# A change to a kernel

A Trainium2 kernel in Tile. Each change is traced through the code before it is run; then its result is given, and at the end why.

## The inputs

From the reference program:

~~~python
D_MODEL = 1024
BATCH = 1
SEQ = 1024
DEPTH = 2
GRID_W = 64
CTX_LEN = 256
N_MIXERS = 2
EPS = 1e-6
D_RNN = 1024
RG_BLOCKS = 8
RG_BLOCK = D_RNN // RG_BLOCKS
CONV_W = 4
CONV_LEFT = 2
RG_C = 8.0
DA_HEADS = 8
DA_HEAD_DIM = D_MODEL // DA_HEADS // 2
ROPE_THETA = 10000.0
Q_BLOCK = 128
N_EXPERTS = 32
N_GROUPS = 4
EXPERTS_PER_GROUP = N_EXPERTS // N_GROUPS
TOP_K = 2
D_EXPERT = 512
MOE_BLOCK = 128
kernel_name = 'hybrid_rglru_diffattn_groupmoe_block'
_drawn_inputs = setup_inputs
def setup_inputs(seed: int = 0) -> dict:
    key = jax.random.key(seed)
    ks = iter(jax.random.split(key, 40))
    f32 = jnp.float32
    nrm = lambda shape, sc: jax.random.normal(next(ks), shape, f32) * sc
    n_rg = (DEPTH + N_MIXERS - 1) // N_MIXERS
    n_da = DEPTH // N_MIXERS
    D = D_MODEL
    a8 = jax.random.uniform(next(ks), (n_rg, 2, D_RNN), f32, 0.9, 0.999)
    p = a8 ** (1.0 / RG_C)
    rg_lambda = jnp.log(p) - jnp.log1p(-p)
    return {
        'x': nrm((BATCH, SEQ, D), 1.0),
        'c': nrm((BATCH, D), 1.0),
        'ctx': nrm((BATCH, CTX_LEN, D), 1.0),
        'c_ctx': nrm((D,), 1.0),
        'w_mod': nrm((DEPTH, D, 6 * D), 0.5 * D ** -0.5),
        'b_mod': nrm((DEPTH, 6 * D), 0.02),
        'norm1_g': 1.0 + nrm((DEPTH, D), 0.05),
        'norm2_g': 1.0 + nrm((DEPTH, D), 0.05),
        'rg_w_in': nrm((n_rg, D, 2 * D_RNN), D ** -0.5),
        'rg_conv_w': nrm((n_rg, CONV_W, D_RNN), CONV_W ** -0.5),
        'rg_conv_b': nrm((n_rg, D_RNN), 0.02),
        'rg_gate_a_w': nrm((n_rg, 2, RG_BLOCKS, RG_BLOCK, RG_BLOCK), RG_BLOCK ** -0.5),
        'rg_gate_a_b': nrm((n_rg, 2, D_RNN), 0.02),
        'rg_gate_x_w': nrm((n_rg, 2, RG_BLOCKS, RG_BLOCK, RG_BLOCK), RG_BLOCK ** -0.5),
        'rg_gate_x_b': nrm((n_rg, 2, D_RNN), 0.02),
        'rg_lambda': rg_lambda,
        'rg_w_out': nrm((n_rg, D_RNN, D), D_RNN ** -0.5),
        'da_w_qkv': nrm((n_da, D, 3 * D), D ** -0.5),
        'da_lambda': nrm((n_da, 4, DA_HEAD_DIM), 0.1),
        'da_subln_g': 1.0 + nrm((n_da, 2 * DA_HEAD_DIM), 0.05),
        'da_w_o': nrm((n_da, D, D), D ** -0.5),
        'router_w': nrm((D, N_EXPERTS), D ** -0.5),
        'router_bias': nrm((N_EXPERTS,), 0.01),
        'moe_w_gate': nrm((DEPTH, N_EXPERTS, D, D_EXPERT), D ** -0.5),
        'moe_w_up': nrm((DEPTH, N_EXPERTS, D, D_EXPERT), D ** -0.5),
        'moe_w_down': nrm((DEPTH, N_EXPERTS, D_EXPERT, D), D_EXPERT ** -0.5),
        'final_g': 1.0 + nrm((D,), 0.05),
    }
def setup_inputs(seed=0):
    import zlib
    import numpy as np
    out = dict(_drawn_inputs(seed))
    spreads = {}
    factors = {'rg_gate_a_b': 6.961, 'rg_gate_x_b': 4.724, 'da_subln_g': 4.146}
    for name, (base, spread) in spreads.items():
        noise = np.random.default_rng([zlib.crc32(name.encode()), seed]).standard_normal(out[name].shape)
        drawn = base * np.exp(spread * noise) if base else spread * noise
        out[name] = __import__('jax').numpy.asarray(drawn.astype(out[name].dtype))
    for name, factor in factors.items():
        out[name] = (out[name] * factor).astype(out[name].dtype)
    return out
~~~

## The kernel

This version passes the check below. Parts that the changes do not touch are left out, as marked.

~~~python
import math
from contextlib import ExitStack
import numpy as np
import concourse.bass as bass
import concourse.tile as tile
from concourse import mybir
from concourse._compat import with_exitstack
from concourse.masks import make_identity
F32 = mybir.dt.float32
F32R = mybir.dt.float32r
I32 = mybir.dt.int32
AF = mybir.ActivationFunctionType
OP = mybir.AluOpType
AX = mybir.AxisListType
PSUM = bass.MemoryType.PSUM
DRAM = bass.MemoryType.DRAM
P = 128
D = 1024
KD = D // P
S = 1024
C = 256
T = S + C
E = 32
F = 512
KF = F // P
NB = 8
UL = 2 + C + 2 + S + 1
UO = UL - 3
XO = C + 2
EPS = 1e-6
BIG = 1.0e30
HEADS = 8
HD = 64
LAMBDA_INIT = 0.8 - 0.6 * math.exp(-0.3)
# ... lines 35 to 40 stand in the diff
def mm3(nc, ps, lh, ll, rh, rl, start, stop):
    nc.tensor.matmul(ps, lh, rh, start=start, stop=False)
    nc.tensor.matmul(ps, ll, rh, start=False, stop=False)
    nc.tensor.matmul(ps, lh, rl, start=False, stop=stop)
@with_exitstack
def model(ctx, tc, A, out, dbg=None, stop=None):
    nc = tc.nc
    dbg = dbg or {}
    ctx.enter_context(tc.manual_schedule())
    def pool(name, bufs=1, side=None, space=None):
        kw = {}
        if space is not None:
            kw["space"] = space
        if side is not None:
            kw["side"] = side
        return tc.alloc_tile_pool(name=name, bufs=bufs, reuse_waits="tile" if space is not DRAM else "pool", **kw)
    dram = pool("dram", space=DRAM)
    modd = [dram.tile([2, 6 * D], F32, name=f"modd{l}") for l in range(2)]
    hsyd = dram.tile([D, T], F32, name="hsyd")
    xd = dram.tile([T, D], F32, name="xd")
    xe = dram.tile([S, D], F32, name="xe")
    od = dram.tile([S, D], F32, name="od")
    h2d = [dram.tile([T, D], F32, name="h2d0"), dram.tile([S, D], F32, name="h2d1")]
    yd = [dram.tile([2 * T, D], F32, name="yd0"), dram.tile([2 * S, D], F32, name="yd1")]
    slotd = [dram.tile([E * T, 3], I32, name="slotd0"), dram.tile([E * S, 3], I32, name="slotd1")]
    const = pool("const")
    ident = const.tile([P, P], F32, name="ident")
    make_identity(nc, ident)
    epst = const.tile([P, 1], F32, name="epst")
    nc.vector.memset(epst, EPS)
    vec = const.tile([P, 120], F32, name="vec")
    cs = const.tile([P, KD, 32], F32, name="cs")
    nc.vector.memset(cs, 0.0)
    crg = const.tile([P, 16], F32, name="crg")
    crn = const.tile([P, 16], F32, name="crn")
    htp = pool("ht", side="right")
    hth = htp.tile([P, KD, T], F32R, name="hth")
    htl = htp.tile([P, KD, T], F32R, name="htl")
    modp = pool("modp")
    rawp = pool("rawp")
    wsp = pool("wsp")
    pb = pool("pb")
    psA = pool("psA", space=PSUM)
    vrow = pb.tile([120, P], F32, name="vrow")
    empty = pb.tile([P, E * T // P, 3], I32, name="empty")
    nc.gpsimd.memset(empty[:, :, 0:2], OOB)
    nc.gpsimd.memset(empty[:, :, 2:3], 0)
    for l, n in ((0, T), (1, S)):
        nc.gpsimd.dma_start(slotd[l].rearrange("(p r) c -> p (r c)", p=P),
                            empty[:, 0:E * n // P, :].rearrange("p r c -> p (r c)"))
    nc.sync.dma_start(vrow[88:96, :], A["c"].rearrange("o (j p) -> (o j) p", p=P))
    nc.sync.dma_start(vrow[96:104, :], A["c_ctx"].rearrange("(j p) -> j p", p=P))
    nc.sync.dma_start(vrow[0:32, :], A["rg_conv_w"][0].rearrange("k (b p) -> (k b) p", p=P))
    nc.sync.dma_start(vrow[32:40, :], A["rg_conv_b"].rearrange("o (b p) -> (o b) p", p=P))
    nc.sync.dma_start(vrow[40:56, :], A["rg_gate_a_b"][0].rearrange("d (b p) -> (d b) p", p=P))
    nc.sync.dma_start(vrow[56:72, :], A["rg_gate_x_b"][0].rearrange("d (b p) -> (d b) p", p=P))
    nc.sync.dma_start(vrow[104:120, :], A["norm1_g"].rearrange("l (j p) -> (l j) p", p=P))
    nc.sync.dma_start(vrow[72:88, :], A["rg_lambda"][0].rearrange("d (b p) -> (d b) p", p=P))
    def mod_load(l, r, j):
        res = []
        for h in range(2):
            wm = modp.tile([P, 1024], F32, name="wm", bufs=4)
            c0 = r * 2048 + h * 1024
            nc.sync.dma_start(wm, A["w_mod"][l].rearrange("(j p) n -> p j n", p=P)[:, j, c0:c0 + 1024])
            res.append(wm)
        return res
    bmod = modp.tile([P, 512], F32, name="bmod")
    nc.vector.memset(bmod, 0.0)
    def mod_bias(l, r):
        for v in range(2):
            for g in range(4):
                nc.sync.dma_start(bmod[32 * g + v:32 * g + v + 1, :],
                                  A["b_mod"][l:l + 1, r * 2048 + g * 512:r * 2048 + (g + 1) * 512])
# ... lines 114 to 124 left out
    def mod_cols(l, mt, ps):
        for cc in range(4):
            nc.tensor.transpose(ps[:, cc * P:(cc + 1) * P], mt[:, cc * P:(cc + 1) * P], ident)
# ... lines 128 to 132 left out
    def mod_steps(l, r, pspool, tag, bufs=1):
        mod_bias(l, r)
        ps = pspool.tile([P, 512], F32, name="mps", tag=tag, bufs=bufs)
# ... lines 136 to 147 left out
    def rsqrt_mean(pl, dst, sums, n, tag="rs", width=D):
# ... lines 149 to 158 left out
    nc.tensor.transpose(vps[:, :120], vrow, ident[:120, :120])
# ... lines 160 to 163 left out
    for _ in mod_steps(0, 0, psA, "mod", 2):
# ... lines 165 to 171 left out
    nc.scalar.activation(t0, t0, AF.Exp, scale=-1.0)
# ... lines 173 to 185 left out
    def src_tok(t):
        return A["ctx"][0, t * P:(t + 1) * P, :] if t < 2 else A["x"][0, (t - 2) * P:(t - 1) * P, :]
    def bcast_mod(dst, l, v, ch, n=D):
        nc.sync.dma_start(dst, modd[l][v, ch * D:ch * D + n].partition_broadcast(P))
    def mod_rows(pl, l, v, ch_shift, ch_scale, gname, tag, gt=None):
        g = pl.tile([P, D], F32, name=f"g{tag}")
        s = pl.tile([P, D], F32, name=f"s{tag}")
        if gt is None:
            gt = pl.tile([P, D], F32, name=f"n{gname}")
            nc.sync.dma_start(gt, A[gname][l].partition_broadcast(P))
# ... lines 196 to 199 left out
    raws = {}
    def w_raw(key, src):
        raw = rawp.tile([P, KD, P], F32, name="raw", bufs=2)
        nc.sync.dma_start(raw, src)
        raws[key] = raw
    ws = {}
    def w_split(key):
        raw = raws.pop(key)
        wh = wsp.tile([P, KD, P], F32R, name="wh", bufs=2)
        wl = wsp.tile([P, KD, P], F32R, name="wl", bufs=2)
        hi_lo(nc, wh, wl, raw)
        ws[key] = (wh, wl)
    win = A["rg_w_in"][0].rearrange("(j p) n -> p j n", p=P)
    def load_u(b):
        w_raw(("u", b), win[:, :, D + b * P:D + (b + 1) * P])
    def load_y(b):
        w_raw(("y", b), win[:, :, b * P:(b + 1) * P])
    def load_g(b):
        gr = pcp.tile([P, 4, P], F32, name="gr", bufs=1)
        nc.sync.dma_start(gr[:, 0:2, :], A["rg_gate_a_w"][0, :, b].rearrange("d k j -> k d j"))
        nc.sync.dma_start(gr[:, 2:4, :], A["rg_gate_x_w"][0, :, b].rearrange("d k j -> k d j"))
        raws[("g", b)] = gr
    def split_g(b):
        gr = raws.pop(("g", b))
# ... lines 224 to 230 left out
    def transpose_tile(dst_ps, src):
        for j in range(KD):
            nc.tensor.transpose(dst_ps[:, j, :], src[:, j * P:(j + 1) * P], ident)
    xn = {}
    ht_ps = {}
    def b_load(t):
        xt = pb.tile([P, D], F32, name="xt", bufs=6)
        nc.sync.dma_start(xt, src_tok(t))
        xn[t] = xt
    def b_norm(t):
        xt = xn[t]
        sq = pb.tile([P, D], F32, name="sq")
# ... lines 243 to 247 left out
    def b_trans(t, pp, tag):
        pt = pp.tile([P, KD, P], F32, name="pt", tag=tag, bufs=2)
        transpose_tile(pt, xn.pop(t))
        ht_ps[t] = pt
    def b_evac(t, l, v):
        pt = ht_ps.pop(t)
        h = pb.tile([P, KD, P], F32, name="hT", bufs=2)
        for j in range(KD):
            nc.scalar.activation(h[:, j, :], pt[:, j, :], AF.Identity, bias=mcol[l][:, v, j:j + 1],
                                 scale=mcol[l][:, v, 8 + j:9 + j])
# ... lines 258 to 262 left out
    def proj_piece(ps, w, piece):
        c0, n = piece
        wh, wl = w
        for j in range(KD):
            mm3(nc, ps[:, :n], wh[:, j, :], wl[:, j, :], hth[:, j, c0:c0 + n], htl[:, j, c0:c0 + n],
# ... lines 268 to 275 left out
    w0 = ws.pop(("u", 0))
# ... lines 277 to 294 left out
    pb.release()
# ... lines 296 to 307 left out
    psA.release()
    psC = pool("psC", space=PSUM)
    fillers = []
    def fill():
        while fillers:
# ... lines 313 to 315 left out
            except StopIteration:
                fillers.pop(0)
    def proj(key, tag, nb, evac):
        w = ws.pop(key)
        for i, pc in enumerate(PIECES):
            ps = psC.tile([P, 512], F32, name="ps_" + tag, tag=tag, bufs=nb)
# ... lines 322 to 335 left out
    def gates(b):
        uc, uh, ul = uts[b]
        gh, gl = ws.pop(("g", b))
        res = []
        for q in range(4):
# ... lines 341 to 343 left out
            for (c0, n) in GP:
                ps = psC.tile([P, 512], F32, name="ps_g", tag="g", bufs=3)
                mm3(nc, ps[:, :n], gh[:, q, :], gl[:, q, :], uh[:, c0:c0 + n], ul[:, c0:c0 + n], True, True)
                nc.scalar.activation(o[:, c0:c0 + n], ps[:, :n], AF.Sigmoid, bias=bias)
            res.append(o)
        return res
    def recur_a(b, gts):
        uc = uts.pop(b)[0]
        ts = []
        for d in range(2):
# ... lines 354 to 358 left out
            nc.scalar.activation(tt_, r, AF.Tanh, scale=crn[:, col])
            nc.scalar.activation(r, r, AF.Exp, scale=crg[:, col])
            nc.scalar.activation(qq, r, AF.Square)
            nc.vector.scalar_tensor_tensor(tt_, qq, 1.0, tt_, op0=OP.add, op1=OP.mult)
            ts.append(tt_)
# ... lines 364 to 382 left out
    def y_block(b):
        y = pcp.tile([P, T], F32, name="y")
# ... lines 385 to 388 left out
        hs = hss.pop(b)
        nc.vector.tensor_tensor(y[:, 0:C], y[:, 0:C], hs[:, 0:C], OP.mult)
        nc.vector.tensor_tensor(y[:, C:T], y[:, C:T], hs[:, XO:UO], OP.mult)
# ... lines 392 to 397 left out
    for rr in [(0, 1), (0, 2), (1, 0), (1, 1), (1, 2)]:
        fillers.append(mod_steps(*rr, psC, "mod"))
# ... lines 400 to 402 left out
            load_g(b + 1)
        if b + 2 < NB:
            load_u(b + 2)
        load_y(b)
        if nxt:
            proj(("u", b + 1), "u", 2, u_evac1)
            split_g(b + 1)
        if b + 2 < NB:
            w_split(("u", b + 2))
        gts = gates(b)
        if nxt:
            u_conv(b + 1)
        ra = recur_a(b, gts)
        if b > 0:
            y_block(b - 1)
        w_split(("y", b))
        hss[b] = recur_b(*ra)
    y_block(NB - 1)
    while fillers:
        fill()
    if "mod" in dbg:
        nc.gpsimd.dma_start(dbg["mod"], modd[0])
    if "hsy" in dbg:
        nc.gpsimd.dma_start(dbg["hsy"], hsyd)
    psC.release()
    pcp.release()
    htp.release()
    if stop == "c":
        for p_ in (wsp, rawp, modp, const, dram):
            p_.release()
        return
    wsp.release()
    rawp.release()
    modp.release()
    con2 = pool("con2")
    ones = con2.tile([P, P], F32, name="ones")
    nc.gpsimd.memset(ones, 1.0)
    upper = con2.tile([P, P], F32, name="upper")
    nc.gpsimd.affine_select(upper, ones, pattern=[[1, P]], compare_op=OP.is_gt, fill=0.0, base=0,
                            channel_multiplier=-1)
    spacer = con2.tile([1, 1], F32, name="spacer")
    ipart = con2.tile([P, 1], I32, name="ipart")
    nc.gpsimd.iota(ipart, pattern=[[0, 1]], base=0, channel_multiplier=1)
    ie_i = con2.tile([P, E], I32, name="ie_i")
    nc.gpsimd.iota(ie_i, pattern=[[1, E]], base=0, channel_multiplier=0)
    ie = con2.tile([P, E], F32, name="ie")
    nc.vector.tensor_scalar(ie, ie_i, 1.0 / 64.0, None, op0=OP.mult)
    rwt = con2.tile([P, KD, E], F32, name="rwt")
    nc.sync.dma_start(rwt, A["router_w"].rearrange("(j p) e -> p j e", p=P))
# ... lines 452 to 457 stand in the diff
        wl = wop.tile([P, KD, D], F32R, name="wol")
        pd = pool("pd")
        ps = pool("psD", space=PSUM)
        variants = sorted(set(v for _, v in order))
        for j in range(KD):
            raw = pd.tile([P, D], F32, name="woraw", bufs=2)
            nc.sync.dma_start(raw, w_src[j * P:(j + 1) * P, :])
            hi_lo(nc, wh[:, j, :], wl[:, j, :], raw)
        gt = pd.tile([P, D], F32, name="n2g")
        nc.sync.dma_start(gt, A["norm2_g"][l].partition_broadcast(P))
        rows = {}
        for v in variants:
            g1 = pd.tile([P, D], F32, name=f"gate{v}")
            bcast_mod(g1, l, v, 2)
            g2, s2, _ = mod_rows(pd, l, v, 3, 4, "norm2_g", f"m{v}", gt)
            rows[v] = (g1, g2, s2)
        macc = pd.tile([P, E], F32, name="macc")
        nc.vector.memset(macc, 0.0)
        st, xt, op_, h2s, lgs, scat, oh = {}, {}, {}, {}, {}, [], {}
        def load(i):
            t, v = order[i]
            xt[i] = pd.tile([P, D], F32, name="xres", bufs=2)
            nc.sync.dma_start(xt[i], x_src(t))
            st[i] = load_st(pd, ps, t)
        def matmuls(i):
            raw = st.pop(i)
            sh = pd.tile([P, KD, P], F32R, name="sth", bufs=2)
            sl = pd.tile([P, KD, P], F32R, name="stl", bufs=2)
            hi_lo(nc, sh, sl, raw)
            o = ps.tile([P, D], F32, name="o", bufs=2)
            for h in range(2):
                c = slice(h * 512, h * 512 + 512)
                for j in range(KD):
                    mm3(nc, o[:, c], sh[:, j, :], sl[:, j, :], wh[:, j, c], wl[:, j, c], j == 0, j == KD - 1)
            op_[i] = o
        def resid(i):
            t, v = order[i]
            g1, g2, s2 = rows[v]
            o, x = op_.pop(i), xt.pop(i)
            x1 = pd.tile([P, D], F32, name="x1", bufs=2)
            nc.vector.tensor_tensor(x1, o, g1, OP.mult)
            nc.vector.tensor_tensor(x1, x1, x, OP.add)
            nc.gpsimd.dma_start(x_dst(t), x1)
            sq = pd.tile([P, D], F32, name="sq2")
            ss = pd.tile([P, 1], F32, name="ss2", bufs=2)
            nc.scalar.activation(sq, x1, AF.Square, accum_out=ss)
            rstd = pd.tile([P, 1], F32, name="rstd2", bufs=2)
            rsqrt_mean(pd, rstd, ss, 1, "r2")
            h2 = pd.tile([P, D], F32, name="h2", bufs=2)
# ... lines 507 to 510 left out
        def router(i):
            h2 = h2s.pop(i)
# ... lines 513 to 517 left out
            for j in range(KD):
                nc.tensor.matmul(lg[:, :E], h2t[:, j, :], rwt[:, j, :], start=(j == 0), stop=(j == KD - 1))
            sc = pd.tile([P, E], F32, name="sc", bufs=2)
            nc.scalar.activation(sc, lg[:, :E], AF.Sigmoid)
            sm = pd.tile([P, E], F32, name="sm", bufs=2)
# ... lines 523 to 535 left out
            o01 = pd.tile([P, 2, E], F32, name="o01", bufs=2)
            tmp = pd.tile([P, E], F32, name="rtmp")
# ... lines 538 to 550 left out
            mt = pd.tile([P, E], F32, name="mtok", bufs=2)
            nc.vector.tensor_tensor(mt, o01[:, 0, :], o01[:, 1, :], OP.add)
            oh[i] = (o01, sel, mt)
        def slots(i):
            t, v = order[i]
            o01, sel, mt = oh.pop(i)
            rk = ps.tile([P, 512], F32, name="rk", bufs=1)
            nc.tensor.matmul(rk[:, :E], upper, mt, start=True, stop=False)
            nc.tensor.matmul(rk[:, :E], ones, macc, start=False, stop=True)
            tmp = pd.tile([P, E], F32, name="rtmp2")
            for k in range(2):
                nc.vector.scalar_tensor_tensor(tmp, o01[:, k, :], 1.0, rk[:, :E], op0=OP.mult, op1=OP.mult,
                                               accum_out=sel[:, 8 + k:9 + k])
            nc.vector.tensor_tensor(macc, macc, mt, OP.add)
            nc.vector.tensor_scalar(sel[:, 10:12], sel[:, 2:4], 64.0, None, op0=OP.mult)
            row = pd.tile([P, 2, 4], I32, name="row", bufs=3)
            nc.vector.scalar_tensor_tensor(row[:, :, 3], sel[:, 8:10], float(E), sel[:, 10:12], op0=OP.mult, op1=OP.add)
            for k in range(2):
                nc.vector.tensor_scalar(row[:, k, 0:1], ipart, t * P, None, op0=OP.add)
                nc.vector.tensor_scalar(row[:, k, 1:2], ipart, k * N + t * P, None, op0=OP.add)
            nc.vector.tensor_copy(row[:, :, 2].bitcast(F32), sel[:, 4:6])
            for k in range(2):
                nc.gpsimd.memset(spacer, 0.0)
                si = nc.gpsimd.indirect_dma_start(
                    out=slotd[l][0:E * N, :], out_offset=bass.IndirectOffsetOnAxis(ap=row[:, k, 3:4], axis=0),
                    in_=row[:, k, 0:3], in_offset=None)
                for o in scat:
                    tc.declare_no_dep(si.ins, o.ins, reason="slots of different tokens")
                scat.append(si)
        n = len(order)
        load(0)
        matmuls(0)
        for i in range(n):
            if i + 1 < n:
                load(i + 1)
                matmuls(i + 1)
            resid(i)
            if i > 0:
                slots(i - 1)
            router(i)
        slots(n - 1)
        ct = ps.tile([P, 512], F32, name="rk", bufs=1)
        nc.tensor.matmul(ct[:, :E], ones, macc, start=True, stop=True)
        nc.vector.tensor_scalar(nblk[l], ct[:, :E], 127.0, None, op0=OP.add)
        nc.vector.tensor_scalar(nblk[l], nblk[l], 7, None, op0=OP.arith_shift_right)
        ps.release()
        pd.release()
        wop.release()
    def st0(pl, ps, t):
        raw = pl.tile([P, KD, P], F32, name="straw", bufs=2)
        c0 = t * P + C if t < XT else (t - XT) * P
        nc.sync.dma_start(raw, hsyd.rearrange("(b p) t -> p b t", p=P)[:, :, c0:c0 + P])
        return raw
    def x_in(t):
        return A["x"][0, t * P:(t + 1) * P, :] if t < XT else A["ctx"][0, (t - XT) * P:(t - XT + 1) * P, :]
    post_mixer(0, T, [(t, 0 if t < XT else 1) for t in range(TT)], st0, A["rg_w_out"][0], x_in,
               lambda t: xd[t * P:(t + 1) * P, :])
    for nm, src in (("x1", xd), ("h2", h2d[0]), ("slots", slotd[0])):
        if nm in dbg and stop == "d":
            nc.gpsimd.dma_start(dbg[nm], src)
    if "nblk" in dbg:
        nc.gpsimd.dma_start(dbg["nblk"], nblk[0])
    if stop == "d":
# ... lines 614 to 753 stand in the diff
        for p_ in (con2, const, dram):
            p_.release()
        return
    htp = pool("ht1", side="right")
    hth = htp.tile([P, KD, T], F32R, name="hth")
    htl = htp.tile([P, KD, T], F32R, name="htl")
    pa = pool("pa")
    pw = pool("pw")
    pe_ = pool("pe")
    psE = pool("psE", space=PSUM)
    wqkv = A["da_w_qkv"][0].rearrange("(j p) n -> p j n", p=P)
    qkvw = {}
    qraw = {}
    def qkv_load(h):
        for s_ in range(3):
            for k in range(2):
                raw = pw.tile([P, 4, P], F32, name="qraw", bufs=6)
                c0 = s_ * D + h * P
                nc.sync.dma_start(raw, wqkv[:, k * 4:(k + 1) * 4, c0:c0 + P])
                qraw[(h, s_, k)] = raw
    def qkv_split(h):
        wh = pw.tile([P, KD, 384], F32R, name="qwh", bufs=1)
        wl = pw.tile([P, KD, 384], F32R, name="qwl", bufs=1)
        for s_ in range(3):
            for k in range(2):
                sl = (slice(None), slice(k * 4, k * 4 + 4), slice(s_ * P, s_ * P + P))
                hi_lo(nc, wh[sl], wl[sl], qraw.pop((h, s_, k)))
        qkvw[h] = (wh, wl)
    cost = pa.tile([P, XT, HD], F32, name="cost")
    sint = pa.tile([P, XT, HD], F32, name="sint")
    nc.sync.dma_start(cost, A["rope_cos"].rearrange("(t p) d -> p t d", p=P))
    nc.sync.dma_start(sint, A["rope_sin"].rearrange("(t p) d -> p t d", p=P))
    nlam = pa.tile([P, 1], F32, name="nlam")
    ssq = con2.tile([P, XT, HEADS], F32, name="ssq")
    lv = pe_.tile([P, 4, HD], F32, name="lv")
    nc.sync.dma_start(lv, A["da_lambda"][0].rearrange("a d -> (a d)").partition_broadcast(P))
    lp = pe_.tile([P, 2, HD], F32, name="lp")
    ls = pe_.tile([P, 2], F32, name="ls")
    nc.vector.tensor_tensor(lp, lv[:, 0::2, :], lv[:, 1::2, :], OP.mult)
    nc.vector.tensor_reduce(ls, lp, AX.X, OP.add)
    nc.scalar.activation(ls, ls, AF.Exp)
    nc.vector.tensor_tensor(nlam, ls[:, 1:2], ls[:, 0:1], OP.subtract)
    nc.vector.tensor_scalar(nlam, nlam, -LAMBDA_INIT, None, op0=OP.add)
    KT, KL, KC, V = [], [], [], []
    def kv_tiles(pl, i):
        KT.append(pl.tile([P, 2, T], F32R, name=f"KT{i}"))
        KL.append(pl.tile([P, T], F32R, name=f"KL{i}"))
        KC.append(pl.tile([P, C], F32R, name=f"KC{i}"))
        V.append(pl.tile([P, TT, P], F32, name=f"V{i}"))
# ... lines 803 to 805 left out
    def qkv(h, t, pp, tag, nb):
        wh, wl = qkvw[h]
        c0, n = (0, 384) if t < XT else (P, 256)
        acc = pp.tile([P, 512], F32, name="qkv", tag=tag, bufs=nb)
        tc_ = slice(t * P, (t + 1) * P)
        for j in range(KD):
            mm3(nc, acc[:, :n], hth[:, j, tc_], htl[:, j, tc_], wh[:, j, c0:c0 + n], wl[:, j, c0:c0 + n],
# ... lines 813 to 831 left out
    def qk_t(h, t, pp, tag, nb):
        qk = QK.pop((h, t))
        b = h % 2
        pt = pp.tile([P, 4, P], F32, name="qkt", tag=tag, bufs=nb)
        tc_ = slice(t * P, (t + 1) * P)
        for i in range(0 if t < XT else 2, 4):
            nc.tensor.transpose(pt[:, i, :], qk[:, i, :, :].rearrange("p a d -> p (a d)"), ident)
# ... lines 839 to 852 left out
    for v in range(2):
        g = pe_.tile([P, D], F32, name=f"grow{v}")
        bcast_mod(g, 0, v, 5)
        grow.append(g)
# ... lines 857 to 859 left out
    def combine_load(l, pl, t, N):
        xt = pl.tile([P, D], F32, name="cx", bufs=2)
        y0 = pl.tile([P, D], F32, name="cy0", bufs=2)
        y1 = pl.tile([P, D], F32, name="cy1", bufs=2)
# ... lines 864 to 866 left out
        nc.sync.dma_start(y1, yd[l][N + t * P:N + (t + 1) * P, :])
# ... lines 868 to 885 left out
    def e_trans(t):
        pt = psE.tile([P, KD, P], F32, name="ept", bufs=2)
        xt, xn_, y1 = e_in.pop(t)
# ... lines 889 to 891 left out
    def e_evac(t):
        pt = hps.pop(t)
        v = 0 if t < XT else 1
        h = eh.pop(t).rearrange("p (j t) -> p j t", j=KD)
        for j in range(KD):
            nc.scalar.activation(h[:, j, :], pt[:, j, :], AF.Identity, bias=mcol[1][:, v, j:j + 1],
                                 scale=mcol[1][:, v, 8 + j:9 + j])
# ... lines 899 to 901 left out
    combine_load(0, pe_, 0, T)
    combine_load(0, pe_, 1, T)
    e_front(0)
    for t in range(TT):
        e_trans(t)
        if t + 2 < TT:
            combine_load(0, pe_, t + 2, T)
# ... lines 909 to 918 left out
    psE.release()
    pe_.release()
# ... lines 921 to 925 left out
    p1 = pf.tile([P, T], F32, name="p1")
    p2 = pf.tile([P, T], F32, name="p2")
    wT = pf.tile([P, TT, P], F32, name="wT")
    sc_ = psF.tile([P, 2, T], F32, name="sc")
# ... lines 930 to 932 left out
    def scores(h, i):
        b = h % 2
        qs = QS.pop((h, i))
        def piece(half, k, first):
            c0, n = SP[half][k]
            o = flat[:, half * T + c0:half * T + c0 + n]
            if not first and (half, k) == (0, 2):
                nc.tensor.matmul(o, qs[:, 0, :], KC[b], start=False, stop=True)
            elif first:
                nc.tensor.matmul(o, qs[:, half, :], KT[b][:, half, c0:c0 + n], start=True, stop=False)
            else:
                r = slice(half * HD, (half + 1) * HD)
                nc.tensor.matmul(o, qs[r, half, :], KL[b][r, c0:c0 + n], start=False, stop=True,
                                 tile_position=(half * HD, 0))
        for (half, k, first) in ((0, 0, 1), (0, 1, 1), (0, 2, 1), (0, 2, 0), (1, 0, 1), (1, 1, 1), (1, 2, 1),
                                 (0, 0, 0), (1, 0, 0), (0, 1, 0), (1, 1, 0), (1, 2, 0)):
            piece(half, k, first)
    def softmax(h, i):
        st = pf.tile([P, 8], F32, name="st", bufs=3)
        for half in range(2):
            nc.vector.tensor_reduce(st[:, half:half + 1], sc_[:, half, :], AX.X, OP.max)
            nc.vector.tensor_scalar(st[:, 2 + half:3 + half], st[:, half:half + 1], -0.125, None, op0=OP.mult)
        for half, p in ((0, p1), (1, p2)):
            nc.scalar.activation(p, sc_[:, half, :], AF.Exp, bias=st[:, 2 + half:3 + half], scale=0.125,
                                 accum_out=st[:, 4 + half:5 + half])
        stat[(h, i)] = st
    def weigh(h, i):
        st = stat[(h, i)]
        nc.vector.reciprocal(st[:, 6:8], st[:, 4:6])
        nc.vector.scalar_tensor_tensor(st[:, 0:1], st[:, 4:5], st[:, 7:8], nlam, op0=OP.mult, op1=OP.mult)
        nc.vector.scalar_tensor_tensor(p1, p2, st[:, 0:1], p1, op0=OP.mult, op1=OP.add)
    def w_t():
        for g in range(3):
            n = 4 if g < 2 else 2
            pt = psF.tile([P, 4, P], F32, name="wtp", tag="m", bufs=3)
            for j in range(n):
                k = g * 4 + j
                nc.tensor.transpose(pt[:, j, :], p1[:, k * P:(k + 1) * P], ident)
            nc.scalar.copy(wT[:, g * 4:g * 4 + n, :], pt[:, 0:n, :])
    def p_v(h, i):
        st = stat.pop((h, i))
        po = psF.tile([P, 512], F32, name="po", tag="m", bufs=3)
        for k in range(TT):
            nc.tensor.matmul(po[:, 0:P], wT[:, k, :], V[h % 2][:, k, :], start=(k == 0), stop=(k == TT - 1))
        ot = pf.tile([P, P], F32, name="ot", bufs=2)
        sq = pf.tile([P, P], F32, name="osq", bufs=1)
        nc.scalar.activation(ot, po[:, 0:P], AF.Copy, scale=st[:, 6:7])
        nc.scalar.activation(sq, ot, AF.Square, accum_out=ssq[:, i, h:h + 1])
        nc.gpsimd.dma_start(od[i * P:(i + 1) * P, h * P:(h + 1) * P], ot)
    steps = [(h, i) for h in range(HEADS) for i in range(XT)]
    todo = {0: [0, 1], 1: [2], 2: [3, 8], 3: [4], 4: [5], 5: [6, 9], 6: [7], 7: []}
    prev = None
    pend = []
    for (h, i) in steps:
        if i == 0 and h + 2 < HEADS:
            qkv_load(h + 2)
        scores(h, i)
        if prev is not None:
            w_t()
# ... lines 992 to 997 stand in the diff
                qkv(h + 1, t, psF, "m", 3)
            while pend:
                qk_t(*pend.pop(0), psF, "m", 3)
# ... lines 1001 to 1007 stand in the diff
    psF.release()
    pf.release()
    pw.release()
    pa.release()
    htp.release()
    if "o" in dbg:
        nc.gpsimd.dma_start(dbg["o"], od)
    sub = con2.tile([P, P], F32, name="sub")
    nc.sync.dma_start(sub, A["da_subln_g"][0].partition_broadcast(P))
    nc.vector.tensor_scalar(sub, sub, 1.0 - LAMBDA_INIT, None, op0=OP.mult)
    ors = con2.tile([P, XT * HEADS], F32, name="ors")
    rsqrt_mean(con2, ors, ssq.rearrange("p t h -> p (t h)"), XT * HEADS, "ors", P)
    def st1(pl, ps, t):
        raw = pl.tile([P, D], F32, name="oraw", bufs=2)
        nc.sync.dma_start(raw, od[t * P:(t + 1) * P, :])
        for h in range(HEADS):
            c = slice(h * P, (h + 1) * P)
            nc.vector.scalar_tensor_tensor(raw[:, c], raw[:, c], ors[:, t * HEADS + h:t * HEADS + h + 1], sub,
                                           op0=OP.mult, op1=OP.mult)
        pt = ps.tile([P, KD, P], F32, name="pt2", bufs=1)
        transpose_tile(pt, raw)
        return pt
    post_mixer(1, S, [(t, 0) for t in range(XT)], st1, A["da_w_o"][0], lambda t: xe[t * P:(t + 1) * P, :],
               lambda t: xd[t * P:(t + 1) * P, :])
    if "x1" in dbg and stop == "w":
        nc.gpsimd.dma_start(dbg["x1"], xd[0:S, :])
        nc.gpsimd.dma_start(dbg["h2"], h2d[1])
    if stop == "w":
# ... lines 1036 to 1042 stand in the diff
    fg = pz.tile([P, D], F32, name="fg")
    nc.sync.dma_start(fg, A["final_g"].partition_broadcast(P))
    combine_load(1, pz, 0, S)
    combine_load(1, pz, 1, S)
    for t in range(XT):
        if t + 2 < XT:
            combine_load(1, pz, t + 2, S)
        xt = combine(1, t, gz)
        ss = pz.tile([P, 1], F32, name="zss", bufs=2)
        nc.scalar.activation(e_in[t][1], xt, AF.Square, accum_out=ss)
        rstd = pz.tile([P, 1], F32, name="zrstd", bufs=2)
        rsqrt_mean(pz, rstd, ss, 1, "zr")
        ot = pz.tile([P, D], F32, name="zo", bufs=2)
        nc.vector.scalar_tensor_tensor(ot, xt, rstd, fg, op0=OP.mult, op1=OP.mult)
        nc.gpsimd.dma_start(out[0, t * P:(t + 1) * P, :], ot)
    pz.release()
    con2.release()
    const.release()
    dram.release()
def _consts():
    n_freq = HD // 4
    tok = np.arange(S)
    inv = (1.0 / (np.float32(10000.0) ** (np.arange(n_freq, dtype=np.float32) / np.float32(n_freq)))).astype(np.float32)
    pos = np.stack([tok // 64, tok % 64], -1).astype(np.float32)
    ang = pos[:, :, None] * inv
    ang = np.broadcast_to(ang[:, :, None, :], (S, 2, 2, n_freq)).astype(np.float32)
    sign = np.array([-1.0, 1.0], np.float32)[None, None, :, None]
    return {"rope_cos": np.cos(ang).astype(np.float32).reshape(S, HD),
            "rope_sin": (np.sin(ang) * sign).astype(np.float32).reshape(S, HD)}
_INS = ["x", "c", "ctx", "c_ctx", "w_mod", "b_mod", "norm1_g", "norm2_g", "rg_w_in", "rg_conv_w", "rg_conv_b",
        "rg_gate_a_w", "rg_gate_a_b", "rg_gate_x_w", "rg_gate_x_b", "rg_lambda", "rg_w_out", "da_w_qkv", "da_lambda",
        "da_subln_g", "da_w_o", "router_w", "router_bias", "moe_w_gate", "moe_w_up", "moe_w_down", "final_g"]
def kernel(**inputs):
    import concourse.bacc as _bacc
    from concourse.bass_utils import run_bass_kernel_spmd as _run
    nc = _bacc.Bacc("TRN2", target_bir_lowering=False, num_devices=1)
    arrays, aps = {}, {}
    data = {n: np.ascontiguousarray(inputs[n]) for n in _INS}
    data.update(_consts())
    for n, a in data.items():
        arrays[f"in_{n}_dram"] = a
        aps[n] = nc.dram_tensor(f"in_{n}_dram", a.shape, mybir.dt.from_np(a.dtype), kind="ExternalInput").ap()
    out = nc.dram_tensor("out_0_dram", (1, S, D), F32, kind="ExternalOutput").ap()
    with tile.TileContext(nc) as tc:
        model(tc, aps, out)
    r = _run(nc, [arrays], core_ids=[0])
    return r.results[0]["out_0_dram"]
~~~

## The check

Each version is built for the chip and then run in the instruction-level simulator with its race detector on. The run must end, and the outputs must be finite and agree with the reference within bounds. A version can fail by a data race, a semaphore race, a deadlock, NaN or inf, wrong values, a read of memory that it has not written, or a refusal by the build. The simulator fills memory that was never written with NaN and refuses most reads of bytes that still belong to an earlier tile. Tile gives a tile its slot at its first write; tiles of one tag take their slots in the order in which the code first writes them, while other ready work may be reordered; a deadlock over slots is found when the kernel is built.

## Change 1, to the kernel above

~~~diff
--- before.py
+++ after.py
@@ -35,6 +35,7 @@
 XT = S // P
 TT = T // P
 OOB = 1 << 20
+NT = 3
 def hi_lo(nc, hi, lo, src):
     nc.scalar.copy(hi, src)
     nc.vector.tensor_tensor(lo, src, hi.bitcast(F32), OP.subtract)
@@ -452,6 +453,15 @@
     rbt = con2.tile([P, E], F32, name="rbt")
     nc.sync.dma_start(rbt, A["router_bias"].partition_broadcast(P))
     nblk = [con2.tile([P, E], I32, name=f"nblk{l}") for l in range(2)]
+    def w_chunk(l, mraw, e, c):
+        raw = mraw.tile([P, 4, F], F32, name="graw", bufs=5)
+        w = A["moe_w_gate" if c % 2 == 0 else "moe_w_up"][l]
+        r0 = (c // 2) * 512
+        nc.sync.dma_start(raw, w[e, r0:r0 + 512, :].rearrange("(p j) f -> p j f", p=P))
+        return raw
+    def w_first(l):
+        mraw = pool("mraw")
+        return mraw, {(0, c): w_chunk(l, mraw, 0, c) for c in range(4)}
     def post_mixer(l, N, order, load_st, w_src, x_src, x_dst, prep=None):
         wop = pool("wop", side="right")
         wh = wop.tile([P, KD, D], F32R, name="woh")
@@ -614,140 +624,175 @@
         for p_ in (con2, const, dram):
             p_.release()
         return
-    def moe(l, N):
+    def moe(l, N, mraw, first):
         gup = pool("gup", side="right")
         pm = pool("pm")
         ps = pool("psM", space=PSUM)
-        wg, wu, wd = A["moe_w_gate"][l], A["moe_w_up"][l], A["moe_w_down"][l]
+        wd = A["moe_w_down"][l]
         tabs = []
-        for j in range(2):
+        for j in range(NT):
             tb = pm.tile([P, E, 3], I32, name=f"tab{j}")
             nc.gpsimd.dma_start(tb, slotd[l][j * P * E:(j + 1) * P * E, :].rearrange("(p e) c -> p e c", e=E))
             tabs.append(tb)
         xbs = [pm.tile([P, D], F32, name=f"xb{i}") for i in range(2)]
         for xb in xbs:
             nc.gpsimd.memset(xb, 0.0)
-        chunks = {}
-        raws = {}
-        def ch_load(e, c):
-            raw = pm.tile([P, 4, F], F32, name="graw", bufs=3)
-            w = wg if c % 2 == 0 else wu
-            r0 = (c // 2) * 512
-            nc.sync.dma_start(raw, w[e, r0:r0 + 512, :].rearrange("(j p) f -> p j f", p=P))
-            raws[(e, c)] = raw
-        def ch_split(e, c):
+        chunks, raws, downs = {}, dict(first), {}
+        def load(e, c):
+            if e >= E:
+                return
+            if c < 4:
+                raws[(e, c)] = w_chunk(l, mraw, e, c)
+            else:
+                wt = pm.tile([P, 2, D], F32, name="wd", bufs=3)
+                nc.sync.dma_start(wt, wd[e].rearrange("(p j) n -> p j n", p=P)[:, (c - 4) * 2:(c - 4) * 2 + 2, :])
+                downs[(e, c - 4)] = wt
+        def split(e, c):
+            if e >= E:
+                return
             raw = raws.pop((e, c))
             h = gup.tile([P, 4, F], F32R, name="gh", bufs=6)
             lo = gup.tile([P, 4, F], F32R, name="gl", bufs=6)
             hi_lo(nc, h, lo, raw)
             chunks[(e, c)] = (h, lo)
-        downs = {}
-        def d_load(e):
-            res = []
-            for h in range(2):
-                wt = pm.tile([P, KF, 512], F32, name="wd", bufs=3)
-                nc.sync.dma_start(wt, wd[e, :, h * 512:(h + 1) * 512].rearrange("(j p) n -> p j n", p=P))
-                res.append(wt)
-            downs[e] = res
         xhl = [(pm.tile([P, KD, P], F32R, name=f"xh{i}"), pm.tile([P, KD, P], F32R, name=f"xl{i}")) for i in range(2)]
         sg = pm.tile([P, F], F32, name="sg")
-        hm = pm.tile([P, F], F32, name="hm")
-        htt = [pm.tile([P, KF, P], F32, name=f"hts{i}") for i in range(2)]
+        hms = [pm.tile([P, F], F32, name=f"hm{i}") for i in range(2)]
+        htt = pm.tile([P, KF, P], F32, name="hts")
         yms = [pm.tile([P, D], F32, name=f"ym{i}") for i in range(2)]
         tabj = pm.tile([P, 1, 3], I32, name="tabj")
         p_x = ps.tile([P, KD, P], F32, name="p_x")
         p_g = ps.tile([P, F], F32, name="p_g")
         p_u = ps.tile([P, F], F32, name="p_u")
         p_h = ps.tile([P, KF, P], F32, name="p_h")
-        p_y = [ps.tile([P, 512], F32, name=f"p_y{i}") for i in range(2)]
+        p_y = ps.tile([P, 2, 512], F32, name="p_y")
         scat = []
         def gather(i, idx):
             nc.gpsimd.indirect_dma_start(out=xbs[i], out_offset=None, in_=h2d[l][0:N, :],
                                          in_offset=bass.IndirectOffsetOnAxis(ap=idx, axis=0),
                                          bounds_check=N - 1, oob_is_err=False)
         def x_t(i):
-            transpose_tile(p_x, xbs[i])
+            xv = xbs[i].rearrange("t (h p j) -> t h j p", h=2, j=4)
+            for k in range(KD):
+                nc.tensor.transpose(p_x[:, k, :], xv[:, k // 4, k % 4, :], ident)
             hi_lo(nc, xhl[i][0], xhl[i][1], p_x)
-        def gate_up(e, i):
+        def gate_up(e, i, c):
             xh, xl = xhl[i]
-            for c in range(4):
-                ch, cl = chunks[(e, c)]
-                for j in range(4):
-                    k = (c // 2) * 4 + j
-                    mm3(nc, p_g if c % 2 == 0 else p_u, xh[:, k, :], xl[:, k, :], ch[:, j, :], cl[:, j, :],
-                        k == 0, k == KD - 1)
-        def act():
+            ch, cl = chunks[(e, c)]
+            for j in range(4):
+                k = (c // 2) * 4 + j
+                mm3(nc, p_g if c % 2 == 0 else p_u, xh[:, k, :], xl[:, k, :], ch[:, j, :], cl[:, j, :],
+                    k == 0, k == KD - 1)
+        def silu():
             nc.scalar.activation(sg, p_g, AF.Silu)
-            nc.vector.tensor_tensor(hm, sg, p_u, OP.mult)
+        def mult(i):
+            nc.vector.tensor_tensor(hms[i], sg, p_u, OP.mult)
         def h_t(i):
+            hv = hms[i].rearrange("t (p j) -> t j p", j=KF)
             for j in range(KF):
-                nc.tensor.transpose(p_h[:, j, :], hm[:, j * P:(j + 1) * P], ident)
-            nc.vector.tensor_copy(htt[i], p_h)
-        def down(e, i, wcol, idx):
-            y = yms[i]
-            for h in range(2):
-                for j in range(KF):
-                    nc.tensor.matmul(p_y[h], htt[i][:, j, :], downs[e][h][:, j, :], start=(j == 0), stop=(j == KF - 1))
-                nc.scalar.activation(y[:, h * 512:(h + 1) * 512], p_y[h], AF.Copy, scale=wcol)
+                nc.tensor.transpose(p_h[:, j, :], hv[:, j, :], ident)
+            nc.vector.tensor_copy(htt, p_h)
+        def down(e, c):
+            for j in range(2):
+                for h in range(2):
+                    nc.tensor.matmul(p_y[:, h, :], htt[:, 2 * c + j, :], downs[(e, c)][:, j, h * 512:(h + 1) * 512],
+                                     start=(c == 0 and j == 0), stop=(c == 1 and j == 1))
+        def y_out(i, wcol, idx):
+            nc.scalar.activation(yms[i], p_y.rearrange("p h n -> p (h n)"), AF.Copy, scale=wcol)
             nc.gpsimd.memset(spacer, 0.0)
             si = nc.gpsimd.indirect_dma_start(out=yd[l][0:2 * N, :],
                                               out_offset=bass.IndirectOffsetOnAxis(ap=idx, axis=0),
-                                              in_=y, in_offset=None, bounds_check=2 * N - 1, oob_is_err=False)
+                                              in_=yms[i], in_offset=None, bounds_check=2 * N - 1, oob_is_err=False)
             for o in scat:
                 tc.declare_no_dep(si.ins, o.ins, reason="rows of different slots")
             scat.append(si)
         def cols(tb, e):
             return tb[:, e, 0:1], tb[:, e, 1:2], tb[:, e, 2:3].bitcast(F32)
-        def block(e, i, tb, ee):
-            gi, si, wc = cols(tb, ee)
-            gather(i, gi)
+        def count(e, engines=None):
+            kw = {} if engines is None else {"engines": engines}
+            return nc.values_load(nblk[l][0:1, e:e + 1], min_val=0, max_val=N // P,
+                                  skip_runtime_bounds_check_because="an expert has at most N tokens", **kw)
+        def gather_if(e, b):
+            nb = count(e, (mybir.EngineType.Pool,))
+            with tc.If(nb > b):
+                gather(e % 2, cols(tabs[b], e)[0])
+        def block(e, i, idx, more=None):
+            _, si, wc = idx
             x_t(i)
-            gate_up(e, i)
-            act()
-            h_t(i)
-            down(e, i, wc, si)
-        for c in range(2):
-            ch_load(0, c)
-            ch_split(0, c)
+            if more is not None:
+                more()
+            for c in range(4):
+                gate_up(e, i, c)
+            silu()
+            mult(1 - i)
+            h_t(1 - i)
+            for c in range(2):
+                down(e, c)
+            y_out(1 - i, wc, si)
+        def blocks(e, b, nb):
+            i = e % 2
+            with tc.If(nb > b):
+                if b < NT:
+                    block(e, i, cols(tabs[b], e), (lambda: gather_if(e, b + 1)) if b + 1 < NT else None)
+                    blocks(e, b + 1, nb)
+                else:
+                    with tc.For_i(b, nb, 1) as j:
+                        nc.gpsimd.dma_start(tabj[:, 0, :], slotd[l].rearrange("(j p e) c -> j p e c", e=E, p=P)[
+                            bass.ds(j, 1), :, e, :].rearrange("o p c -> (o p) c"))
+                        gather(i, tabj[:, 0, 0:1])
+                        block(e, i, cols(tabj, 0))
+        def tail(e):
+            i = e % 2
+            _, si, wc = cols(tabs[0], e)
+            return [lambda: h_t(i), lambda: down(e, 0), lambda: (down(e, 1), y_out(i, wc, si))]
         gather(0, cols(tabs[0], 0)[0])
+        gather(1, cols(tabs[0], 1)[0])
+        split(0, 0)
+        load(1, 0)
+        split(0, 1)
+        load(1, 1)
+        load(0, 4)
+        load(0, 5)
         x_t(0)
+        gather_if(0, 1)
+        old = [lambda: None] * 3
         for e in range(E):
             i = e % 2
-            gi, si, wc = cols(tabs[0], e)
-            for c in (2, 3):
-                ch_load(e, c)
-            d_load(e)
-            if e + 1 < E:
-                gather(1 - i, cols(tabs[0], e + 1)[0])
-                for c in (0, 1):
-                    ch_load(e + 1, c)
-            for c in (2, 3):
-                ch_split(e, c)
-            gate_up(e, i)
+            split(e, 2)
+            load(e + 1, 2)
+            gate_up(e, i, 0)
+            old[0]()
+            split(e, 3)
+            load(e + 1, 3)
+            gate_up(e, i, 1)
+            old[1]()
+            if e > 0:
+                load(e, 5)
+            split(e + 1, 0)
+            load(e + 2, 0)
+            gate_up(e, i, 2)
+            silu()
+            old[2]()
+            load(e + 1, 4)
             if e + 1 < E:
                 x_t(1 - i)
-                ch_split(e + 1, 0)
-            act()
-            h_t(i)
+            split(e + 1, 1)
+            load(e + 2, 1)
+            gate_up(e, i, 3)
+            mult(i)
+            blocks(e, 1, count(e))
             if e + 1 < E:
-                ch_split(e + 1, 1)
-            down(e, i, wc, si)
-            nb = nc.values_load(nblk[l][0:1, e:e + 1], min_val=0, max_val=N // P,
-                                skip_runtime_bounds_check_because="an expert has at most N tokens")
-            with tc.If(nb > 1):
-                block(e, i, tabs[1], e)
-                with tc.If(nb > 2):
-                    with tc.For_i(2, nb, 1) as j:
-                        nc.gpsimd.dma_start(tabj[:, 0, :], slotd[l].rearrange("(j p e) c -> j p e c", e=E, p=P)[
-                            bass.ds(j, 1), :, e, :].rearrange("o p c -> (o p) c"))
-                        block(e, i, tabj, 0)
-            for c in range(4):
-                chunks.pop((e, c))
-            downs.pop(e)
+                gather_if(e + 1, 1)
+            if e + 2 < E:
+                gather(i, cols(tabs[0], e + 2)[0])
+            old = tail(e)
+        for step in old:
+            step()
         ps.release()
         pm.release()
         gup.release()
-    moe(0, T)
+        mraw.release()
+    moe(0, T, *w_first(0))
     if "y" in dbg:
         nc.gpsimd.dma_start(dbg["y"], yd[0])
     if stop == "m":
@@ -992,6 +1037,7 @@
         softmax(h, i)
         if prev is not None:
             p_v(*prev)
+        weigh(h, i)
         if h + 1 < HEADS:
             new = todo[i]
             for t in new:
@@ -1001,7 +1047,6 @@
             pend += [(h + 1, t) for t in new]
             if i == XT - 1 and h + 2 < HEADS:
                 qkv_split(h + 2)
-        weigh(h, i)
         prev = (h, i)
     w_t()
     p_v(*prev)
@@ -1036,7 +1081,7 @@
         for p_ in (con2, const, dram):
             p_.release()
         return
-    moe(1, S)
+    moe(1, S, *w_first(1))
     pz = pool("pz")
     gz = pz.tile([P, D], F32, name="gz")
     bcast_mod(gz, 1, 0, 5)
~~~

### Trace

1. Hunks in order.
- `NT = 3`: a constant for table tiles.
- `w_chunk`/`w_first`: new left pool `mraw`, tag `graw`, 5 slots of [128,4,512] fp32. Rows are now split `(p j)`.
- `moe`: three tables; `wd` as [128,2,1024], 3 slots; `hms` doubled, `htt` single; `p_y` one two-bank tile; strided transposes; a tail deferred into the next expert; conditional gathers; nested `blocks`.
- Attention: `weigh(h, i)` moves ahead of the next head's qkv work.
- Both `moe` calls take `*w_first(l)`.

2. Weight layout. The chunk at `r0 = (c // 2) * 512` puts row r0+4p+j on partition p, index j. `xv` has view `t (h p j) -> t h j p`, so `xv[:, k // 4, k % 4, :]` picks columns 512h+4p+j. For k=5: h=1, j=1, column 513+4p. `gate_up` for c=2, j=1 has k=5 and weight row 512+4p+1. The contraction rows agree. The 16-byte step stays in the free dimension of fp32 SBUF, aligned and legal for TensorE.

3. Down layout. `hv[:, j, :]` picks columns 4p+j. `wd[e]` as `(p j) n` puts row 4p+j on partition p, and half c holds j=2c and 2c+1. `down` pairs `htt[:, 2 * c + j, :]` with `[:, j, ...]` of half c. For c=1, j=1 both are index 3. Equal.

4. PSUM. `p_x` 2 banks, `p_g` 1, `p_u` 1, `p_h` 1, `p_y` 2: seven of eight. Does one half's start clear the other's partial sum? Each h is 512 fp32, a whole bank. The Trainium skill's PSUM page limits a clear to the output's bank, so the two groups are independent. Starts come at c=0,j=0 and last adds at c=1,j=1. Matmuls into `p_g` between the two `down` calls use another bank. `y_out` reads two banks after both groups end, and its dependency covers both.

5. `graw`, 5 slots, numbering chunk (e,c) as 4e+c. First loads are 0..3. Load 4 takes the fifth slot, after split 0. Load 5 needs slot 0, whose reader split 0 precedes. Trip e=0: split 2, load 6 (slot of 1, split already), split 3, load 7 (slot of 2), split 4, load 8 (slot of 3), split 5, load 9 (slot of 4, split already). Middle e=10: load 46 needs 41, split in trip 9. At e=31 the guards return for e+1 and e+2. Each wait points to earlier code, so no cycle arises.

6. `gh`/`gl`, 6 slots. split(e,2) is number 4e+2 and replaces 4e-4=(e-1,0), whose last reads are in trip e-1 and its conditional blocks. split(e+1,1) replaces (e-1,3). While `blocks(e)` runs, the live ones are (e,0..3), (e+1,0), (e+1,1): exactly six.

7. `wd`, 3 slots. Order: (0,4),(0,5),(1,4),(1,5),(2,4). At e=1, `load(e, 5)` replaces (0,4); its last reader `down(0, 0)` is `old[1]`, just above. `load(e + 1, 4)` replaces (0,5) after `old[2]`. Blocks of expert 1 have both halves. At e=0 the skipped load was made before the loop. At e=31 the final steps read (31,4) and (31,5), never replaced.

8. Deferred state. Does `blocks(e)` spoil what the tail needs? `mult(i)` fills `hms[i]`; blocks use `hms[1-i]` and `yms[1-i]`, whose earlier `hms` contents `old[0]` has read. The tail runs `h_t(i)` in trip e+1, before `mult(1-i)` there. `htt` is filled in `old[0]` and read by `old[1]`, `old[2]` with no block between. `silu` follows c=2, which finishes `p_g` with k=7; `p_u` finishes with c=3 before `mult`. `sg` is overwritten by a block only after `mult(i)`.

9. Gathers. Experts 0 and 1 start in `xbs[0]`, `xbs[1]`, both memset first. After `x_t(0)`, `gather_if(0, 1)` refills `xbs[0]` only if the count exceeds 1; only then does block 1 read it. In block 1, `more` fetches block 2 after its transpose. Block 2 passes no `more`; from b=3, `For_i` loads `tabj` and gathers afresh. Then `gather(i, ... e + 2)` follows every read of `xbs[i]`, while `gather_if(e + 1, 1)` refills `xbs[1-i]`, already transposed to `xhl[1-i]`. An omitted row keeps finite old data and its scatter index is out of range. With a count of 1 or 0, block-0 data stays.

10. Pool-only conditional. A count is read on Pool and guards one Pool gather. Could a reader outside hang or race when the branch is not taken? The reader's guard uses the same `nblk` cell, or a later unconditional gather rewrites the buffer. Semaphores across the branch are generated, not hand-written. Nothing printed contradicts it, though whether the builder accepts this nesting is unprinted.

11. `weigh`. `w_t()` of the previous step reads `p1` before `softmax` rewrites it. `weigh` now follows `p_v(*prev)`, which uses another `st`. `qkv` touches neither `p1`, `p2` nor `st` in printed lines; the next `w_t` still follows. `st[:, 6:7]` is written before its `p_v`.

12. Space in bytes per partition. `mraw` 5·8192=40960. `gup` 12·8192=98304. `pm`: `wd` 24576, `xb` 8192, `xh/xl` 16384, `sg` 2048, `hm` 4096, `hts` 2048, `ym` 8192, tables 1152, `tabj` 32: 66720. Sum 205984. Visible `const`, padded: 512+32+480+1024+64+64=2176. `con2`: 512+512+32+32+128+128+1024+128+256=2752. So far: 210912. `con2` also holds `ssq` 256, `sub` 512, `ors` 256: 211936. The Trainium skill's SBUF page gives about 208 KiB. That leaves about 900 for `mcol` and the temporaries of `rsqrt_mean` in `con2`, whose lines are left out. If `mcol` is two tiles of 32 fp32 (256 in all) and there are two temporaries of 256, it fits narrowly. An overflow is not shown.

13. Release order: `ps`, `pm`, `gup`, `mraw`; the left side is unwound in stack order. `raws` starts as `dict(first)` with keys (0,0..3), matching `split(0, 0)`.

14. Weighing. Layouts, rotations and deferred reads all close. The riskiest new access is the refill of `xbs` under a Pool-only branch, closed by the matching `tc.If(nb > b)` around its reader. The residual danger is the build: space within about 1 KiB. The forecast is a pass.

Verdict before the run: it passes the check (chance of passing: 77 in 100).

### Result

The version passed the check.

## Why change 1 passed

A near version deadlocked:

~~~text
DeadlockException: Deadlock detected!
Tile wd_5047 (needed by I-5048, InstDMACopy from kernel.py::647) is waiting for a slot of tag 'wd' (without tag= or offset=, a tile's tag is its name) of pool 'pm' (bufs=3); all of that tag's slots are held by wd_4960, wd_4962, wd_5016.
If the tiles on a line above must be live at the same time, raise bufs= for their tag or give some of them another tag.
  line 1113, in kernel: with tile.TileContext(nc) as tc:
~~~

From that version to this one (the hunks that bear on the fault; 7 others are left out):

~~~diff
--- before.py
+++ after.py
@@ -744,26 +767,21 @@
             gate_up(e, i, 1)
             old[1]()
+            if e > 0:
+                load(e, 5)
             split(e + 1, 0)
             load(e + 2, 0)
-            load(e + 1, 4)
             gate_up(e, i, 2)
             silu()
             old[2]()
+            load(e + 1, 4)
             if e + 1 < E:
                 x_t(1 - i)
             split(e + 1, 1)
             load(e + 2, 1)
-            load(e + 1, 5)
             gate_up(e, i, 3)
             mult(i)
-            nb = nc.values_load(nblk[l][0:1, e:e + 1], min_val=0, max_val=N // P,
-                                skip_runtime_bounds_check_because="an expert has at most N tokens")
-            with tc.If(nb > 1):
-                block(e, i, tabs[1], e)
-                with tc.If(nb > 2):
-                    with tc.For_i(2, nb, 1) as j:
-                        nc.gpsimd.dma_start(tabj[:, 0, :], slotd[l].rearrange("(j p e) c -> j p e c", e=E, p=P)[
-                            bass.ds(j, 1), :, e, :].rearrange("o p c -> (o p) c"))
-                        block(e, i, tabj, 0)
+            blocks(e, 1, count(e))
+            if e + 1 < E:
+                gather_if(e + 1, 1)
             if e + 2 < E:
                 gather(i, cols(tabs[0], e + 2)[0])
~~~

The place where this could most easily have broken is the rotation of tag `wd`, three slots for two half-tiles per expert, because the down products of expert e are deferred by `tail(e)` into trip e+1. The rule, from the message and the stated slot behaviour, is that a tile needing a slot cannot wait on readers that have to come after its load, as here under `tc.manual_schedule()` with a `tc.If` of all engines between them.

In the near version, trip 0 issues `load(e + 1, 4)` and then `load(e + 1, 5)`. The three slots then likely hold (0,4), (0,5) and (1,4), matching `wd_4960, wd_4962, wd_5016`, and `wd_5047` is (1,5). It needs the slot of (0,4), whose last reader `down(0, 0)` runs as `old[1]()` in trip 1, after that load. The build finds the cycle.

In the passing version `if e > 0: load(e, 5)` stands just after `old[1]()`, so (1,5) takes the slot of (0,4) after its last read. `load(e + 1, 4)` stands after `old[2]()`, so (2,4) takes the slot of (0,5) after its last read. Trip 0 adds only (1,4), in the third slot. In a middle trip e, `load(e, 5)` follows the last read of (e-1,4). The same two lines hold in every later trip.

On a chip. No chip run of this version is shown, and a pass in the simulator leaves that open.

The trace in hindsight. The forecast was right. Step 7 decided it: it ran the `wd` order (0,4), (0,5), (1,4), (1,5), (2,4) against three slots and placed each load after `old[1]` or `old[2]`. Recounted: 7 PSUM banks, six live `gh`/`gl` chunks, 66720 bytes in `pm`, 211936 with `ssq`, `sub` and `ors`, about 900 left. Step 12 rested on left-out lines for `mcol` and the `rsqrt_mean` temporaries, and step 10 left open whether the builder takes the nested Pool-only branch. The pass settles both for the build. Step 14 named the `xbs` refill as the riskiest access, whereas the near run broke at `wd`, which step 7 had closed.

To carry over. When a change defers a tile's last reader into the next loop trip, list the loads of that tag in code order against `bufs`, and check that the reader freeing each reused slot stands before the load that takes it.
